# A change to a kernel

A Trainium2 kernel in Tile. Each change is traced through the code before it is run; then its result is given, and at the end why.

## The inputs

From the reference program:

~~~python
D_MODEL = 1024
BATCH = 1
SEQ = 256
DEPTH = 2
GRID_W = 64
CTX_LEN = 256
NORM_EPS = 1e-6
N_BRANCH = 3
D_BRANCH = D_MODEL
D_RNN = D_BRANCH
LRU_BLOCKS = 8
LRU_BLOCK_W = D_RNN // LRU_BLOCKS
LRU_C = 8.0
RNN_CONV = 4
D_HYENA = D_BRANCH
HYENA_ORDER = 2
HYENA_SHORT = 3
HYENA_BANDS = 16
HYENA_EMB = 2 * HYENA_BANDS + 1
HYENA_FFN = 64
HYENA_MIN_DECAY = 3.07
HYENA_MAX_DECAY = 15.35
D_SSM = D_BRANCH
SSM_HEAD_DIM = 64
SSM_HEADS = D_SSM // SSM_HEAD_DIM
SSM_GROUPS = 2
SSM_STATE = 128
SSM_CONV = 4
SSM_CHUNK = 128
D_XBC = D_SSM + 2 * SSM_GROUPS * SSM_STATE
D_FF = -(-8 * D_MODEL // (3 * 256)) * 256
IN_SIZES = (D_RNN, D_RNN, (HYENA_ORDER + 1) * D_HYENA, D_SSM, D_XBC + 2 * SSM_HEADS, N_BRANCH * D_MODEL)
D_IN = sum(IN_SIZES)
kernel_name = 'hybrid_rglru_hyena_ssd_prefix_block'
~~~

The reference program's inputs, by name, type and shape:

~~~text
x: float32 [1, 256, 1024]
c: float32 [1, 1024]
ctx: float32 [1, 256, 1024]
c_ctx: float32 [1024]
w_mod: float32 [2, 1024, 6144]
b_mod: float32 [2, 6144]
norm_mix: float32 [2, 1024]
norm_ffn: float32 [2, 1024]
w_in: float32 [2, 1024, 10784]
rnn_conv_w: float32 [2, 4, 1024]
rnn_conv_b: float32 [2, 1024]
rnn_gate_a_w: float32 [2, 2, 8, 128, 128]
rnn_gate_a_b: float32 [2, 2, 1024]
rnn_gate_x_w: float32 [2, 2, 8, 128, 128]
rnn_gate_x_b: float32 [2, 2, 1024]
rnn_lambda: float32 [2, 2, 1024]
hy_short_w: float32 [2, 3, 3072]
hy_short_b: float32 [2, 3072]
hy_w1: float32 [2, 33, 64]
hy_b1: float32 [2, 64]
hy_w2: float32 [2, 64, 64]
hy_b2: float32 [2, 64]
hy_w3: float32 [2, 64, 4096]
hy_freq: float32 [2, 64]
hy_decay: float32 [2, 4096]
hy_bias: float32 [2, 2, 1024]
ssm_conv_w: float32 [2, 4, 1536]
ssm_conv_b: float32 [2, 1536]
ssm_a_log: float32 [2, 2, 16]
ssm_dt_bias: float32 [2, 2, 16]
ssm_d: float32 [2, 16]
ssm_norm: float32 [2, 1024]
w_branch: float32 [2, 3, 1024, 1024]
w_out: float32 [2, 1024, 1024]
w_up: float32 [2, 1024, 5632]
w_down: float32 [2, 2816, 1024]
final_norm: float32 [1024]
~~~

## The kernel

This version passes the check below. Parts that the changes do not touch are left out, as marked.

~~~python
import math
from contextlib import ExitStack
import numpy as np
import concourse.bass as bass
import concourse.tile as tile
from concourse import mybir
F32 = mybir.dt.float32
F32R = mybir.dt.float32r
AF = mybir.ActivationFunctionType
ALU = mybir.AluOpType
PSUM = bass.MemoryType.PSUM
DRAM = bass.MemoryType.DRAM
UNIT_LAGS = ((2, 2, 2), (4, 4, 6))
R_LAG = 40
LATE = 3
FILT_LAG = (1, 2)
MODSTEP = 3
PREP_LAG = 8
NB = ((0, 0, 5), (1, 2, 2), (2, 2, 2))
HX = {2: (0,), 4: (1,), 6: (2,)}
P = 128
DEPTH = 2
NEG = -1.0e30
DEBUG = False
SPLIT_LAG = 4
D = 1024
KT = D // P
NTOK = 256
T = 2 * NTOK
GW = 64
GR = NTOK // GW
EPS = 1e-6
NFF = 22
FF_PARTS = ((0, 8), (8, 8), (16, 6))
LRU_C = 8.0
MT_RX, MT_RG, MT_Z, MT_P1, MT_P2, MT_SZ, MT_X, MT_B, MT_C, MT_GT, MT_DT = 0, 8, 16, 24, 32, 40, 48, 56, 58, 60, 84
NMT = 85
COLS = (
# ... lines 39 to 44 left out
COL_OFF = {}
# ... lines 46 to 49 left out
NCOL = _o
TABLES = {AF.Exp: "exp", AF.Tanh: "exp", AF.Sigmoid: "sigmoid", AF.Sqrt: "sqrt", AF.Gelu_apprx_tanh: "gelu",
          AF.Silu: "silu", AF.Sin: "sin"}
class Flow:
    def __init__(self, blk):
        self.b = blk
        self.tiles = []
        self.pos = self.ndma = self.nsplit = 0
        self.gens = []
        self.res = {}
        self.raw = {}
        self.split = {}
        self.held = set()
    def add(self, key, src, spans, n, kt=KT, need=None):
        self.tiles.append((key, src, spans, n, kt, need))
    def spawn(self, gen):
        self.gens.append([gen, 0])
        return gen
    def mark(self, key, val=True):
        self.res[key] = val
# ... lines 70 to 94 left out
    def gens_step(self):
        for g in list(self.gens):
            w = g[1]
            if isinstance(w, int):
                if w > 1:
                    g[1] = w - 1
                    continue
            elif w not in self.res:
                continue
            while True:
                if not isinstance(w, int):
                    val = self.res[w]
                else:
                    val = None
                if w in self.held:
                    self.held.discard(w)
                try:
                    w = g[0].send(val)
                except StopIteration:
                    self.gens.remove(g)
                    break
                w = 1 if w is None else w
                g[1] = w
                if isinstance(w, int) or w not in self.res:
                    break
    def busy(self, gens):
        live = [g[0] for g in self.gens]
        return any(g in live for g in gens)
    def drain(self, gens):
        n = 0
        if DEBUG:
            print("drain", self.b.l, self.pos, [(g[0].__name__, g[1]) for g in self.gens])
        while self.busy(gens):
            self.gens_step()
            n += 1
            assert n < 1000, [g[1] for g in self.gens]
        if DEBUG:
            print('   steps', n)
# ... lines 133 to 167 left out
    def run(self, key):
        while True:
            k = self.tiles[self.pos][0]
            self.tile()
            if k == key:
                return
class Block:
    def __init__(self, tc, a, out, es):
        self.tc = tc
        self.nc = tc.nc
        self.a = a
        self.out = out
        self.es = es
        self.f = Flow(self)
        self.ring = (3, 2)
        self.l = 0
        self.table, self.before, self.group = None, [], []
    def pool(self, name, bufs=1, space=None, es=None):
        es = es or self.es
        if space is None:
            return es.enter_context(self.tc.tile_pool(name=name, bufs=bufs))
        return es.enter_context(self.tc.tile_pool(name=name, bufs=bufs, space=space))
    @staticmethod
    def t(pool, shape, tag, dt=F32, bufs=None):
        return pool.tile(list(shape), dt, tag=tag, name=tag, bufs=bufs)
    def mm(self, out, lhsT, rhs, start=True, stop=True):
        self.nc.tensor.matmul(out=out, lhsT=lhsT, rhs=rhs, start=start, stop=stop)
    def tr(self, out, in_):
        n = in_.shape[0]
        self.nc.tensor.transpose(out, in_, self.ident[0:n, 0:n])
    def act(self, out, in_, func=AF.Identity, bias=None, scale=None):
        kw = {}
        if bias is not None:
            kw["bias"] = bias
        if scale is not None:
            kw["scale"] = scale
        ins = self.nc.scalar.activation(out=out, in_=in_, func=func, **kw).ins
        table = TABLES.get(func)
        if table is None:
            return
        if table != self.table:
            self.table, self.before, self.group = table, self.group, []
        for name in self.group[:1] or self.before:
            self.tc.add_manual_dep(ins, name,
                                   mybir.DependencyInfo(mybir.DependencyClass.NoSync, mybir.DependencyReason.DATA),
                                   reason="activation table order")
        self.group.append(ins.name)
    def tt(self, out, in0, in1, op, eng=None):
        (eng or self.nc.vector).tensor_tensor(out=out, in0=in0, in1=in1, op=op)
    def stt(self, out, in0, scalar, in1, op0, op1):
        self.nc.vector.scalar_tensor_tensor(out=out, in0=in0, scalar=scalar, in1=in1, op0=op0, op1=op1)
    def ts(self, out, in0, s1, op0, s2=None, op1=None):
        if op1 is None:
            self.nc.vector.tensor_scalar(out=out, in0=in0, scalar1=s1, scalar2=None, op0=op0)
        else:
            self.nc.vector.tensor_scalar(out=out, in0=in0, scalar1=s1, scalar2=s2, op0=op0, op1=op1)
    def col(self, name, i=0, n=1, rows=P):
        o, w = COL_OFF[name]
        return self.pp[:rows, o + i:o + i + n]
    def pc(self):
        return self.t(self.ps_c, [P, T], "c")
    def setup(self):
        nc, a, t = self.nc, self.a, self.t
        self.cp = self.pool("cp")
        self.base = self.pool("base")
        self.ps_mm = self.pool("ps_mm", 3, PSUM)
        self.ps_a = self.pool("ps_a", 2, PSUM)
        self.ps_b = self.pool("ps_b", 1, PSUM)
        self.ps_c = self.pool("ps_c", 2, PSUM)
        self.dram = self.pool("dram", 1, DRAM)
        cp = self.cp
# ... lines 239 to 241 left out
        nc.sync.dma_start(out=ident, in_=a["ident"])
        ones = t(cp, [P, P], "ones")
        nc.vector.memset(ones, 1.0)
        epsc = t(cp, [P, 1], "epsc")
        nc.vector.memset(epsc, EPS)
        self.ident, self.ones, self.epsc = ident, ones, epsc
        silc = t(cp, [P, KT, 32], "silc")
        nc.vector.memset(silc, 0.0)
        self.act(silc[:, :, 0:2].rearrange("p k s -> p s k"), cs.rearrange("p (s k) -> p s k", s=2), AF.Silu)
        self.silc = silc
        misc = t(cp, [P, 4], "misc")
        nc.gpsimd.dma_start(out=misc, in_=a["misc"])
        self.tneg = misc[:, 0:2]
        self.maska = misc[:, 2:3]
        identr = t(cp, [P, P], "identr", F32R)
# ... lines 257 to 259 left out
        for l in range(DEPTH):
            pp = t(cp, [P, NCOL], f"pp{l}")
            nc.gpsimd.dma_start(out=pp, in_=a["cols"][l])
            modt = t(cp, [P, 6, KT, 2], f"modt{l}")
            self.pps.append(pp)
            self.modts.append(modt)
    def add_in(self, mt, key, lo=0, perm=False):
        spans = [(lo, T)]
# ... lines 268 to 270 left out
        for s, e in spans:
            cm = perm and s >= NTOK
            def pick(name, s=s, e=e, cm=cm):
                def f(k):
                    v = getattr(self, name)[:, k, s:e]
                    return v.rearrange("p (r w) -> p w r", r=GR) if cm else v
                return f
            view = (lambda o: o.rearrange("p (w r) -> p w r", r=GR)) if cm else (lambda o: o)
            out.append((s - lo, e - lo, view, pick("hhi"), pick("hlo")))
        self.f.add(key, self.a["w_in"][self.l, mt], out, T - lo)
    def add_plain(self, key, src, n, rhi, rlo, kt=KT, need=None, cut=False):
        spans = [(0, n, lambda o: o, rhi, rlo)]
        if cut and n > NTOK:
            spans = [(s, s + NTOK, lambda o: o, lambda k, s=s: rhi(k)[:, s:s + NTOK], lambda k, s=s: rlo(k)[:, s:s + NTOK])
                     for s in range(0, n, NTOK)]
        self.f.add(key, src, spans, n, kt, need)
    def mods(self, l, qs):
        todo = [(q, k) for q in qs for k in range(KT)]
        sts = []
        def load(i):
            if i < len(todo):
                st = self.t(self.wm, [P, KT * P], "wm", bufs=self.nwm)
                self.wmq.dma_start(out=st, in_=self.a["w_mod"][l, todo[i][0], todo[i][1]])
                sts.append(st)
        ahead = self.nwm - 1
        for i in range(ahead):
            load(i)
        yield 2 * self.modstep
        for i, (q, k) in enumerate(todo):
            load(i + ahead)
            if k == 0:
                ps = self.t(self.ps_b, [P, T], "b")
            for j in range(4):
                self.mm(ps[32 * j:32 * j + 32, 0:256], self.silc[:, k], sts[i][:, 256 * j:256 * j + 256],
                        start=(k == 0), stop=(k == KT - 1))
            yield self.modstep
            if k == KT - 1:
                row = self.t(self.base, [P, 256], "btmp", bufs=3)
                self.act(row, ps[:, 0:256])
                yield self.modstep
                pt = self.t(self.ps_b, [P, T], "b")
                for h in range(2):
                    self.tr(pt[:, h * P:h * P + P], row[:, h * P:h * P + P])
                o, _ = COL_OFF["b_mod"]
                bm = self.pps[l][:, o + q * KT:o + q * KT + KT]
                for h in range(2):
                    src = pt[:, h * P:h * P + P].rearrange("p (j s) -> p j s", j=4)[:, :, 0:2]
                    dst = self.modts[l][:, q].rearrange("p (j h) s -> p h j s", h=2)[:, h]
                    b = bm.rearrange("p (j h) -> p h j", h=2)[:, h].unsqueeze(2).to_broadcast([P, 4, 2])
                    self.tt(dst, src, b, ALU.add)
    def rms_r(self, sq_sum, n, f=1.0, keep=True):
        nb = n // P
        ps = self.pc()
        for b in range(nb):
            self.mm(ps[:, b:b + 1], sq_sum[:, b * P:b * P + P], self.ones[:, 0:1])
        rc = self.t(self.base, [P, 4], "rc")
        self.act(rc[:, 0:nb], ps[:, 0:nb], AF.Sqrt, bias=self.epsc, scale=f / D)
        self.nc.vector.reciprocal(out=rc[:, 0:nb], in_=rc[:, 0:nb])
        ps = self.pc()
        for b in range(nb):
            self.mm(ps[:, b * P:b * P + P], rc[:, b:b + 1].to_broadcast([P, P]), self.ident)
        if not keep:
            return ps
# ... lines 334 to 336 left out
    def sqrt_table(self):
        self.act(self.t(self.base, [P, 1], "dummy"), self.epsc, AF.Sqrt)
    def sq_acc(self, acc, k, xs, s0=0):
        for s, x in enumerate(xs, s0):
            sl = slice(s * NTOK, s * NTOK + NTOK)
            if k == 0:
                self.act(acc[:, sl], x, AF.Square)
            else:
                sq = self.t(self.base, [P, T], "btmp", bufs=3)
                self.act(sq[:, sl], x, AF.Square)
                self.tt(acc[:, sl], acc[:, sl], sq[:, sl], ALU.add)
    def g_sumsq(self, x, acc):
        yield 6
        for k in range(KT):
            self.sq_acc(acc, k, [x[0][:, k], x[1][:, k]])
            yield 1
    def g_norm(self, l, xs, mi, acc, qsh, wname, out, wait=None):
# ... lines 354 to 358 left out
        am = self.t(self.base, [P, KT, 2], "am")
        w = self.pps[l][:, o:o + KT].unsqueeze(2).to_broadcast([P, KT, 2])
        self.stt(am, mod[:, qsh + 1], 1.0, w, ALU.add, ALU.mult)
        if not wait:
# ... lines 363 to 379 left out
    def softplus_cols(self, sc, x, out):
        ab, e, s, s2, p = sc
        self.act(ab, x, AF.Abs)
        self.act(e, ab, AF.Exp, scale=-1.0)
        self.ts(s, e, 2.0, ALU.add)
        self.nc.vector.reciprocal(out=s, in_=s)
# ... lines 386 to 393 left out
    def silu2(self, out, x):
        n = x.shape[-1]
        th = self.t(self.ssd_pool, [P, T], "th")
        self.act(th[:, 0:n], x, AF.Tanh, scale=0.5)
        self.stt(out, th[:, 0:n], 1.0, x, ALU.add, ALU.mult)
    def conv(self, u, ps, w0, wstep, wname, bcol, taps):
        c = lambda k: self.col(wname, w0 + k * wstep)
        self.act(u, ps, AF.Identity, bias=bcol, scale=c(taps[0][0]))
        uv = u.rearrange("p (s n) -> p s n", n=NTOK)
        pv = ps.rearrange("p (s n) -> p s n", n=NTOK)
        for k, sh in taps[1:]:
            if sh < 0:
                o, i = uv[:, :, -sh:], pv[:, :, 0:NTOK + sh]
            else:
                o, i = uv[:, :, 0:NTOK - sh], pv[:, :, sh:]
            self.stt(o, i, c(k), o, ALU.mult, ALU.add)
    TAPS4 = ((2, 0), (1, -1), (0, -2), (3, 1))
    TAPS3 = ((1, 0), (0, -1), (2, 1))
    def ssd_start(self, last):
# ... lines 413 to 416 left out
        reset = self.rt("u0", 64)
        nc.gpsimd.dma_start(out=reset, in_=a["reset"])
        self.reset = reset
        mst = self.rt("u1", cols=2 * P + 32)
        nc.gpsimd.dma_start(out=mst, in_=a["masksel"])
        self.maskr = t(pl, [P, 2, P], "maskr", F32R)
        self.sel = t(pl, [P, 32], "sel", F32R)
        self.mst = mst
        av = t(pl, [P, 64], "av")
        nc.gpsimd.dma_start(out=av, in_=a["a_log"][self.l].partition_broadcast(P))
        self.av = av
        dsk = t(pl, [P, 16], "dsk")
        nc.gpsimd.dma_start(out=dsk, in_=a["ssm_d"][self.l].partition_broadcast(P))
        self.dsk = dsk
        self.btok = t(pl, [P, 2, 4, P], "btok")
# ... lines 432 to 435 left out
        if not last:
            y.append(t(self.base, [P, KT, NTOK], "yl"))
        self.ys = y
    def g_prep(self):
        nc = self.nc
        yield PREP_LAG
        self.act(self.av, self.av, AF.Exp)
        self.f.mark(("avok", self.l))
        yield PREP_LAG
# ... lines 445 to 452 left out
    def rt(self, tag, rows=P, cols=T):
        return self.t(self.rg_pool, [P, T], tag)[0:rows, 0:cols]
    def g_dt(self):
# ... lines 456 to 470 left out
        dta = h[6].rearrange("p (c h) -> p c h", c=4)
        self.stt(dta, dtt, -1.0, self.av.unsqueeze(1).to_broadcast([P, 4, 64]), ALU.mult, ALU.mult)
        yield 4
        pt2 = self.pc()
        for c in range(4):
            self.tr(pt2[0:64, c * P:c * P + P], dta[:, c])
        acum = self.rt("w1", 64)
        nc.vector.tensor_tensor_scan(out=acum[0:32], data0=self.reset[0:32], data1=pt2[0:32], initial=0.0,
                                     op0=ALU.mult, op1=ALU.add)
# ... lines 480 to 490 left out
        pe = self.pc()
        self.mm(pe[:, 0:256], self.ones[0:64, :], dg.rearrange("p c h -> p (c h)"))
        pa = self.pc()
        for c in range(4):
            self.tr(pa[:, c * 64:c * 64 + 64], acum[:, c * P:c * P + P])
        dec = t(pl, [P, 4, 64], "dec")
        self.act(dec.rearrange("p c h -> p (c h)"), pe[:, 0:256], AF.Exp)
        aend = h[9].rearrange("p (c h) -> p c h", c=4)
        self.act(aend.rearrange("p c h -> p (c h)"), pe[:, 0:256])
        pav = pa[:, 0:256].rearrange("p (c h) -> p c h", c=4)
        ea = t(pl, [P, 4, 64], "ea")
        self.act(ea, pav, AF.Exp)
        nega = t(pl, [P, 4, 64], "nega")
        self.act(nega, pav, AF.Identity, scale=-1.0)
        yield 1
        wst = t(pl, [P, 4, 64], "wstt")
        self.tt(wst, aend, nega, ALU.add)
        self.act(wst, wst, AF.Exp)
        self.tt(wst, wst, dtt, ALU.mult)
        self.dtt, self.stk, self.dec, self.ea, self.nega, self.wst = dtt, stk, dec, ea, nega, wst
        self.f.mark(("dtok", self.l))
    def g_bc(self, g):
# ... lines 513 to 525 left out
        self.silu2(cc, cc)
        self.act(self.btok[:, g].rearrange("p c n -> p (c n)"), pt, scale=0.25)
        yield 3
        pt = self.pc()
        for c in self.yc:
            o = c * P - y0
            self.mm(pt[:, o:o + P], b[:, c * P:c * P + P], cc[:, o:o + P])
        self.act(self.cb[:, g], pt[:, 0:ny], scale=0.25)
        self.ct[g] = cc
        self.f.mark(("bcok", self.l, g))
    def g_x(self, j):
# ... lines 537 to 548 left out
        for c in range(4):
            self.tr(pt[:, c * P:c * P + P], xc[:, c * P:c * P + P])
        self.act(self.xt[g][:, :, jj * P:jj * P + P], pt.rearrange("p (c n) -> p c n", c=4), scale=0.5)
        self.f.mark(("xok", self.l, j))
    def g_z(self, j):
        if j > 1:
            yield ("gdone", self.l, j - 2)
        ps = yield ("Z", j)
        zs = self.t(self.ssd_pool, [P, self.ny], "zs", bufs=2)
        self.silu2(zs, ps[:, 0:self.ny])
        self.f.mark(("zok", self.l, j), zs)
    def g_states(self, g):
# ... lines 561 to 568 left out
        hd = lambda v: v.rearrange("p (h e) -> p h e", h=8)
        sc = lambda v, c, d: v[:, c, d * 32 + g * 8:d * 32 + g * 8 + 8].unsqueeze(2).to_broadcast([P, 8, 64])
        yi = t(pl, [P, len(yc), 512], "yi")
        self.yi[g] = yi
        order = ((0, 1, 2, 3), (1, 0, 3, 2))
        xw = {}
        def weigh(n):
            for d in range(2):
                c = order[d][n]
                x = t(pl, [P, 512], "xw", bufs=2)
                self.tt(hd(x), hd(xt[:, c]), sc(self.wst, c, d), ALU.mult, eng=nc.gpsimd)
                xw[d] = x
        weigh(0)
        dk = self.dsk[:, 8 * g:8 * g + 8].unsqueeze(2).to_broadcast([P, 8, 64])
        for c in yc:
            self.tt(hd(yi[:, c - yc[0]]), hd(xt[:, c]), dk, ALU.mult, eng=nc.gpsimd)
        yield 2
        h = [None, None]
        for n in range(4):
            for d in range(2):
                c = order[d][n]
                if n and c in yc:
                    pin = self.pc()
                    self.mm(pin, self.ct[g][:, c * P - y0:c * P - y0 + P], h[d])
                    tmp = t(pl, [P, 512], "yt")
                    self.tt(hd(tmp), hd(pin), sc(self.ea, c, d), ALU.mult)
# ... lines 595 to 597 left out
                pst = self.pc()
                self.mm(pst, self.btok[:, g, c], xw[d])
                if n == 0:
                    h[d] = t(pl, [P, 512], f"h{d}")
# ... lines 602 to 610 left out
    def g_heads(self, g):
# ... lines 612 to 617 left out
        em, py, xd = {}, {}, {}
        def weigh(jj, d):
            x = t(pl, [P, nyc, P], "xd", bufs=3)
            h = d * 32 + 8 * g + 2 * jj
            self.tt(x.rearrange("p c (h e) -> p c h e", h=2),
                    xt[:, yc[0]:, jj * P:jj * P + P].rearrange("p c (h e) -> p c h e", h=2),
                    self.dtt[:, yc[0]:, h:h + 2].unsqueeze(3).to_broadcast([P, nyc, 2, 64]), ALU.mult,
                    eng=self.nc.gpsimd)
            xd[jj, d] = x
        weigh(0, 0)
        for i in range(len(units) + 2):
            if i >= 2:
                jj, e, d = units[i - 2]
                if e == 0 and d == 0:
                    p = t(self.ps_b, [P, T], "b")
                    py[jj] = p
                    for c in range(nyc):
                        self.mm(p[:, c * P:c * P + P], yi[:, c, jj * P:jj * P + P], self.ident, start=(c == 0), stop=False)
                m = em.pop(i - 2)
                for c in range(nyc):
                    self.mm(py[jj][e * 64:e * 64 + 64, c * P:c * P + P], xd[jj, d][:, c, e * 64:e * 64 + 64],
                            m[:, c * P:c * P + P], start=False, stop=(d == 1 and c == nyc - 1))
                if e == 1 and d == 1:
                    zs = yield ("zok", self.l, 4 * g + jj)
                    self.gate(4 * g + jj, py[jj], zs)
                    self.f.mark(("gdone", self.l, 4 * g + jj))
            if i < len(units):
                jj, e, d = units[i]
                if e == 0 and d == 0:
                    weigh(jj, 1)
                if e == 0 and d == 1 and jj < 3:
                    weigh(jj + 1, 0)
                h = 2 * (4 * g + jj) + e
                hx = d * 32 + h
                pr = t(self.ps_a, [P, T], "a")
                ix = d * 16 + h
                self.mm(pr[:, 0:ny], self.sel[:, ix:ix + 1].to_broadcast([P, P]), self.stk[:, y0:T],
                        start=True, stop=False)
                self.mm(pr[:, 0:ny].rearrange("p (c n) -> p c n", n=P), self.identr,
                        self.maskr[:, d].unsqueeze(1).to_broadcast([P, nyc, P]), start=False, stop=True)
                m = t(pl, [P, ny], "em", bufs=3)
                em[i] = m
                for c in yc:
                    o = c * P - y0
                    self.act(m[:, o:o + P], pr[:, o:o + P], AF.Exp, bias=self.nega[:, c, hx:hx + 1])
            if 1 <= i <= len(units):
                m = em[i - 1]
# ... lines 665 to 667 left out
    def gate(self, j, yt, zs):
        ys = []
        for s0 in range(0, self.ny, NTOK):
# ... lines 671 to 675 left out
            else:
                self.tt(y, tin, zin, ALU.mult)
            ys.append(y)
        self.sq_acc(self.yacc, j, ys)
        if j == KT - 1:
# ... lines 681 to 694 left out
    def g_lru(self, last, yout):
        nc, t, pl, l = self.nc, self.t, self.rg_pool, self.l
        gp = nc.gpsimd
        y0 = NTOK if last else 0
        n = T - y0
        for pr in range(KT // 2):
            js = (2 * pr, 2 * pr + 1)
            gws, us = [], []
            for e, j in enumerate(js):
                gw = t(pl, [P, 4, P], f"gw{e}")
                gp.dma_start(out=gw, in_=self.a["gate_w"][l, j])
                gws.append(gw)
            for e, j in enumerate(js):
                ps = yield ("rx", j)
                u = self.rt(f"u{e}")
                self.conv(u, ps, j, KT, "rnn_conv_w", self.col("rnn_conv_b", j), self.TAPS4)
                us.append(u)
            yield 2
            rr, ii, aa = [], [], []
            for e, j in enumerate(js):
                r = t(pl, [P, 2, T], f"r{e}")
                i = t(pl, [P, 2, T], f"i{e}")
                for d in range(2):
                    for g, out, name in ((0, r, "rnn_gate_a_b"), (2, i, "rnn_gate_x_b")):
                        ps = self.pc()
                        self.mm(ps, gws[e][:, g + d], us[e])
                        self.act(out[:, d], ps, AF.Sigmoid, bias=self.col(name, d * KT + j))
                rr.append(r)
                ii.append(i)
            yield 1
            for e in range(2):
                self.tt(ii[e], ii[e], us[e].unsqueeze(1).to_broadcast([P, 2, T]), ALU.mult, eng=gp)
            for e, j in enumerate(js):
                av = [self.rt(f"w{e}"), None]
                for d in (1, 0):
# ... lines 730 to 732 left out
                    a = av[1 - d]
                    self.act(a, rr[e][:, d], AF.Exp, scale=self.c8[:, q:q + 1])
                    self.act(rr[e][:, d], rr[e][:, d], AF.Tanh, scale=self.ch[:, q:q + 1])
                    yield 1
                aa.append((av[1], av[0]))
            pgs = []
            for j in js:
                ps = yield ("rg", j)
                pgs.append(ps)
            gls = []
            for e in range(2):
                gl = t(pl, [P, n], "gl", bufs=2)
                self.act(gl, pgs[e][:, 0:n], AF.Gelu_apprx_tanh)
                gls.append(gl)
            for e in range(2):
                self.act(rr[e], rr[e], AF.Sqrt)
# ... lines 749 to 754 left out
                yield 1
                h, av = r[:, 0], aa[e][0]
                nc.vector.tensor_tensor_scan(out=h, data0=av, data1=i[:, 0], initial=0.0, op0=ALU.mult, op1=ALU.add)
                h, av = r[:, 1], aa[e][1]
                for s in range(2):
                    sl = slice(s * NTOK, s * NTOK + NTOK)
                    ini = 0.0 if s == 0 else h[:, 0:1]
                    nc.vector.tensor_tensor_scan(out=h[:, sl][:, ::-1], data0=av[:, sl][:, ::-1],
                                                 data1=i[:, 1, sl][:, ::-1], initial=ini, op0=ALU.mult, op1=ALU.add)
                self.tt(r[:, 0, y0:T], r[:, 0, y0:T], r[:, 1, y0:T], ALU.add, eng=gp)
                yield 1
                self.tt(gls[e], gls[e], r[:, 0, y0:T], ALU.mult)
                gp.dma_start(out=yout[j][:, 0:n], in_=gls[e])
    def g_hy_start(self):
        nc, a, t, pl = self.nc, self.a, self.t, self.hy_pool
        inv = t(pl, [P, 4, P], "inv")
        nc.gpsimd.dma_start(out=inv, in_=a["inv"])
        fst = t(pl, [P, 4, P], "t1")
        nc.gpsimd.dma_start(out=fst, in_=a["fwd"])
        fhi = t(pl, [P, 4, P], "fhi", F32R)
        flo = t(pl, [P, 4, P], "flo", F32R)
        self.inv, self.fhi, self.flo = inv, fhi, flo
        self.ks = {}
        for i in range(4):
            self.load_ks(i // 2, i % 2)
        yield 5
        self.act(fhi, fst)
        self.tt(flo, fst, fhi.bitcast(F32), ALU.subtract)
        self.f.mark(("fok", self.l))
    def sin_rr(self, x, q, outs):
        big = 12582912.0
        self.ts(q, x, 1.0 / (2.0 * math.pi), ALU.mult)
        self.ts(q, q, big, ALU.add)
        self.ts(q, q, big, ALU.subtract)
        for c in (6.28125, 1.93500518798828125e-3, 3.0199159819567529e-7):
            self.stt(x, q, -c, x, ALU.mult, ALU.add)
        lim = 3.1415925
        self.ts(x, x, lim, ALU.min, -lim, ALU.max)
        for o in outs:
            self.act(o, x, AF.Sin)
    def g_filters(self, l, fp, sets):
        nc, a, t = self.nc, self.a, self.t
        col = lambda name: self.pps[l][:64, COL_OFF[name][0]:COL_OFF[name][0] + 1]
        emb = t(fp, [33, NTOK], "emb")
        self.wmq.dma_start(out=emb, in_=a["emb"])
        w1 = t(fp, [33, 64], "w1")
        self.wmq.dma_start(out=w1, in_=a["hy_w1"][l])
        w2 = t(fp, [64, 64], "w2")
        self.wmq.dma_start(out=w2, in_=a["hy_w2"][l])
        kbas = t(fp, [P, 5, P], "kbas")
        nc.gpsimd.dma_start(out=kbas, in_=a["kbas"])
        h2 = t(fp, [P, 2, NTOK], "h2")
        fr = col("hy_freq")
        x, q, h1 = (sets[0][0][i][0:64, 0:NTOK] for i in range(3))
        ps = self.pc()
        self.mm(ps[0:64, 0:NTOK], w1, emb)
        self.ts(x, ps[0:64, 0:NTOK], col("hy_b1"), ALU.add, fr, ALU.mult)
        yield 2 * FILT_LAG[l]
        self.sin_rr(x, q, [h1])
        yield 2 * FILT_LAG[l]
        ps = self.pc()
        self.mm(ps[0:64, 0:NTOK], w2, h1)
        self.ts(x, ps[0:64, 0:NTOK], col("hy_b2"), ALU.add, fr, ALU.mult)
        nc.vector.memset(h2, 0.0)
        yield 2 * FILT_LAG[l]
        self.sin_rr(x, q, [h2[0:64, 0], h2[64:128, 1]])
        yield 2 * FILT_LAG[l]
        def work(i):
            for jp in range(i, KT // 2, len(sets)):
                if i:
                    yield 1
                yield from self.filt(l, jp, fp, kbas, h2, *sets[i])
        self.fgens = [self.f.spawn(work(i)) for i in range(len(sets))]
    def slots(self):
        w = [self.t(self.base, [P, KT, T], tag) for tag in ("hhi", "hlo")]
        return [w[i // KT][:, i % KT] for i in range(11)], w[1][:, 3:KT], self.ps_c, "c"
    def filt(self, l, jp, fp, kbas, h2, sl, ks, pool, ptag):
        nc, t = self.nc, self.t
        fs = FILT_LAG[l]
        gp = nc.gpsimd
        pc = lambda: t(pool, [P, T], ptag)
        hv = {(ti, d): sl[2 * ti + d] for ti in range(2) for d in range(2)}
        acc, s0, dcs = sl[4], sl[5], sl[6:8]
        dcy, w3 = sl[8:10], sl[10]
        q = gp
        q.dma_start(out=w3, in_=self.a["hy_w3"][l, jp])
        for d in range(2):
            src = self.a["hy_decay"][l, jp, d * 512:d * 512 + 512]
            if l:
                q.dma_start(out=dcy[d], in_=src.partition_broadcast(P))
            else:
                q.dma_start(out=dcy[d][0:1], in_=src.unsqueeze(0))
        yield 2 * fs
        for n, (d, ti) in enumerate(((0, 0), (0, 1), (1, 0), (1, 1))):
            dc = dcs[n % 2]
            if l == 0 and ti == 0:
                pd = pc()
                self.mm(pd, self.ones[0:1], dcy[d][0:1])
                self.act(dcy[d], pd)
            self.act(dc, dcy[d], AF.Exp, scale=self.tneg[:, ti:ti + 1])
            ps = pc()
            self.mm(ps, h2[:, d, ti * P:ti * P + P], w3)
            h = hv[ti, d]
            if ti == 0:
                self.stt(h, ps, self.maska, dc, ALU.mult, ALU.mult)
            else:
                self.tt(h, ps, dc, ALU.mult)
            yield fs
            if n == 0:
                self.act(acc, h, AF.Abs)
            else:
                self.act(dc, h, AF.Abs)
                self.tt(acc, acc, dc, ALU.add)
        a0, a1, b0, b1 = hv[0, 0], hv[0, 1], hv[1, 0], hv[1, 1]
        s1, d0, d1 = dcs[0], dcs[1], b0
        self.tt(s0, a0, a1, ALU.add)
        self.tt(d0, a0, a1, ALU.subtract, eng=gp)
        self.tt(s1, b0, b1, ALU.add)
        self.tt(d1, b0, b1, ALU.subtract, eng=gp)
        yield fs
        pt = pc()
        for b in range(4):
            self.mm(pt[:, b:b + 1], acc[:, b * P:b * P + P], self.ones[:, 0:1])
            self.mm(pt[:, 4 + b:5 + b], w3[:, b * P:b * P + P], h2[:, 0, 0:1])
        kc = self.kcol[l][:, jp]
        inv, cb, k0 = kc[:, 0:4], kc[:, 4:8], kc[:, 8:12]
        self.act(k0, pt[:, 4:8])
        self.act(inv, pt[:, 4:8], AF.Abs)
        self.tt(inv, inv, pt[:, 0:4], ALU.add)
        nc.vector.reciprocal(out=inv, in_=inv)
        self.tt(cb, inv, k0, ALU.mult)
        o, _ = COL_OFF["hy_bias"]
        hb = self.pps[l][:, o:o + 2 * KT].rearrange("p (o j) -> p o j", o=2)[:, :, 2 * jp:2 * jp + 2]
        self.tt(cb.rearrange("p (o j) -> p o j", o=2), cb.rearrange("p (o j) -> p o j", o=2), hb, ALU.add)
        sp, sm, dm, dp = a0, s0, a1, b0
        self.tt(sp, s0, s1, ALU.add)
        self.tt(sm, s0, s1, ALU.subtract)
        self.tt(dm, d0, d1, ALU.subtract, eng=gp)
        self.tt(dp, d0, d1, ALU.add, eng=gp)
        yield 2 * fs
        for n, src in enumerate((sp, sm, sp, dm, dp)):
            ps = pc()
            self.mm(ps, kbas[:, n], src)
            self.act(ks[:, n], ps)
            yield fs
        q.dma_start(out=self.kd[l, jp], in_=ks)
    def load_ks(self, jp, o):
        k = self.t(self.hy_pool, [P, 5, 256], f"ks{o}", bufs=2)
        self.nc.gpsimd.dma_start(out=k, in_=self.kd[self.l, jp][:, :, o * 256:o * 256 + 256])
        self.ks[jp, o] = k
    def g_part(self, u, n, js, w):
        t, pl = self.t, self.hp_pool
# ... lines 907 to 917 left out
    def spawn_parts(self, u, js, w):
        for n in range(3):
            self.f.spawn(self.g_part(u, n, js, w))
    def g_unit(self, u, js, un, jp, yout, last):
        nc, t, pl = self.nc, self.t, self.hy_pool
        yl = UNIT_LAGS[last]
        rev = slice(NTOK - 1, P - 1, -1)
        w = NTOK if last else T
        if u or not last:
            self.spawn_parts(u, js, w)
        nb = 2 if last else 1
# ... lines 929 to 932 left out
        for o in range(2):
# ... lines 934 to 945 left out
            yield ("fok", self.l)
            fc = t(self.ps_a, [P, 2, 256], "a")
            fs = t(self.ps_a, [P, 2, 256], "a")
            for f, grp, b, src in ((fc, 0, 0, 0), (fc, 1, 1, 1), (fs, 0, 2, 1), (fs, 1, 3, 0)):
                self.mm(f[:, grp], self.fhi[:, b], th[:, src], start=True, stop=False)
                self.mm(f[:, grp], self.fhi[:, b], tl[:, src], start=False, stop=False)
                self.mm(f[:, grp], self.flo[:, b], th[:, src], start=False, stop=True)
            ks = self.ks[jp, o]
            def kv(sl):
                if last:
                    return ks[:, sl]
                return ks[:, sl, un * P:un * P + P].unsqueeze(2).to_broadcast([P, 2, 2, P])
            def fv(f):
                return f if last else f.rearrange("p g (s c) -> p g s c", s=2)
# ... lines 960 to 971 left out
            self.tt(qq, qq, t2, ALU.subtract)
            if (last or un == 1) and jp + 2 < KT // 2:
                self.load_ks(jp + 2, o)
            p = yield ("part", self.l, u, o + 1)
            yield yl[2]
            uv = t(self.ps_b, [P, 2, 2, P], "b")
            for s in range(2):
                c = slice(s * P, s * P + P)
                self.mm(uv[:, 0, s], pp[:, 0, c], self.inv[:, 0], start=True, stop=False)
                self.mm(uv[:, 0, s], qq[:, 1, c], self.inv[:, 3], start=False, stop=True)
                self.mm(uv[:, 1, s], pp[:, 1, c], self.inv[:, 1], start=True, stop=False)
                self.mm(uv[:, 1, s], qq[:, 0, c], self.inv[:, 2], start=False, stop=True)
            inv, cb = self.kcol[self.l][:, jp, 0:4], self.kcol[self.l][:, jp, 4:8]
            vs = pp[:, 0].rearrange("p (s n) -> p s n", s=2)
            g = t(pl, [P, 2, NTOK], "t1")
            for sp, ti in spans:
                iv, cv = inv[:, o * 2 + ti:o * 2 + ti + 1], cb[:, o * 2 + ti:o * 2 + ti + 1]
                self.act(vs[:, sp], uv[:, 1, sp], AF.Identity, scale=iv)
                self.stt(g[:, sp, 0:P], z[:, sp, 0:P], cv, vs[:, sp], ALU.mult, ALU.add)
                self.stt(g[:, sp, rev], z[:, sp, rev], cv, vs[:, sp], ALU.mult, ALU.subtract)
                self.stt(g[:, sp, 0:P], uv[:, 0, sp], iv, g[:, sp, 0:P], ALU.mult, ALU.add)
                self.stt(g[:, sp, rev], uv[:, 0, sp], iv, g[:, sp, rev], ALU.mult, ALU.add)
            if last and o:
                self.tt(yout[:, js[0]:js[0] + 2], p, g, ALU.mult)
            else:
# ... lines 997 to 1001 left out
        if not last:
            nc.gpsimd.dma_start(out=yout[js[0]], in_=z.rearrange("p s n -> p (s n)"))
    def g_split(self, b, yd, n):
        t = self.t
        def tiles():
            bufs = 1 if n > NTOK else 2
            self.sb[b] = tuple(t(self.sp_pool, [P, KT, n], tag, F32R, bufs=bufs) for tag in ("shi", "slo"))
            return self.sb[b]
        if b == 2:
# ... lines 1011 to 1024 left out
            if n > NTOK:
                self.m.append(t(self.base, [P, KT, NTOK], "yl"))
        else:
            ys = []
            def load(j):
                if b and n <= NTOK:
                    ys.append(yd[:, j])
                    return
                y = t(self.sp_pool, [P, n], "yld", bufs=3 if n > NTOK else 2)
                self.nc.gpsimd.dma_start(out=y, in_=yd[j][:, 0:n])
                ys.append(y)
            if b:
                yield ("split", self.l, 0)
# ... lines 1038 to 1040 left out
            yield ("splitgo", self.l, b)
            yield R_LAG if n <= NTOK and not b else 1
            shi, slo = tiles()
            for j in range(KT):
# ... lines 1045 to 1051 left out
    def g_branch(self, b, n):
        t = self.t
        gs = {}
        def gates():
            for j in range(KT):
                ps = yield ("gt", b, j)
                gs[j] = t(self.base, [P, T], "btmp", bufs=3)[:, 0:n]
                self.act(gs[j], ps[:, 0:n], AF.Tanh, scale=0.5)
        self.gate_gen = self.f.spawn(gates())
        for j in range(KT):
# ... lines 1062 to 1074 left out
    def split_m(self, j):
        a = self.t(self.v_pool, [P, T], "vh", F32R, bufs=11)
        b = self.t(self.v_pool, [P, T], "vl", F32R, bufs=11)
        for s, m in enumerate(self.m):
            sl = slice(s * NTOK, s * NTOK + NTOK)
            self.act(a[:, sl], m[:, j], scale=0.5)
            self.stt(b[:, sl], m[:, j], 0.5, a[:, sl].bitcast(F32), ALU.mult, ALU.subtract)
        self.mh.append(a)
        self.ml.append(b)
    @staticmethod
    def by_stream(key, ns):
        if ns == 1:
            return [(key + (j,), j, (0,)) for j in range(KT)]
        j0 = KT - LATE
        return [(key + (j,), j, range(ns)) for j in range(j0)] + [(key + (j, s), j, (s,)) for s in range(ns) for j in range(j0, KT)]
    def residual(self, ps, xin, x, q, mi, j, ss, acc):
        for s in ss:
            o = s * NTOK if len(ss) > 1 else 0
            self.stt(x[s][:, j], ps[:, o:o + NTOK], self.modt[:, q, j, mi[s]:mi[s] + 1], xin[s], ALU.mult, ALU.add)
        if acc is not None:
            self.sq_acc(acc, j, [x[s][:, j] for s in ss], ss[0])
            if j == KT - 1:
                for s in ss:
                    self.f.mark((("sum", self.l, q), s))
    def g_out(self, xprev, xnew, mi, acc):
        xp = {}
        for key, j, ss in self.by_stream(("wo",), len(xnew)):
            if j not in xp:
                xp[j] = xprev(j)
            if j == 4 and ss[0] == 0:
                self.sqrt_table()
            ps = yield key
            self.residual(ps, xp[j], xnew, 2, mi, j, ss, acc)
# ... lines 1108 to 1120 left out
    def g_down(self, x, mi, acc):
        for i in range(len(FF_PARTS)):
            end = i == len(FF_PARTS) - 1
            for key, j, ss in self.by_stream(("dn", i), len(x) if end else 1):
                if not end:
                    ss = range(len(x))
                if end and j == 2:
                    self.sqrt_table()
                ps = yield key
                self.residual(ps, [xx[:, j] for xx in x], x, 5, mi, j, ss, acc if end else None)
    def plan(self, last):
# ... lines 1132 to 1134 left out
        X = lambda j: self.add_in(MT_X + j, ("X", j), perm=True)
        Z = lambda j: self.add_in(MT_SZ + j, ("Z", j), lo=y0)
        H = lambda i, j: self.add_in(MT_Z + 8 * i + j, ("hy", i, j), lo=y0)
        RX = lambda j: self.add_in(MT_RX + j, ("rx", j))
        RG = lambda j: self.add_in(MT_RG + j, ("rg", j), lo=y0)
        GT = lambda b, j: self.add_in(MT_GT + b * KT + j, ("gt", b, j), lo=y0)
        WB = lambda b, j: self.add_plain(("wb", b, j), a["w_branch"][l, b, j], n, lambda k: self.sb[b][0][:, k],
# ... lines 1142 to 1158 left out
        def s_branch(j):
            WB(2, j)
            if j + 2 < KT:
                GT(2, j + 2)
        def sr_branch():
            for j in range(KT):
                s_branch(j)
                yield
            GT(0, 0)
            for j in range(KT):
                if j + 1 < KT:
                    GT(0, j + 1)
                WB(0, j)
                yield
# ... lines 1173 to 1186 left out
        for b in (1,) if last else (0, 1):
            GT(b, 0)
            for j in range(KT):
                if j + 1 < KT:
                    GT(b, j + 1)
                WB(b, j)
        def add_streams(key, src, hi, lo, kt, ns):
            for ky, j, ss in self.by_stream(key, ns):
                w = n if ns == 1 else len(ss) * NTOK
                o = ss[0] * NTOK
                self.add_plain(ky, src(j), w, lambda k, o=o, w=w: hi(k)[:, o:o + w], lambda k, o=o, w=w: lo(k)[:, o:o + w], kt)
        add_streams(("wo",), lambda j: a["w_out"][l, j], lambda k: self.mh[k], lambda k: self.ml[k], KT, n // NTOK)
        def up(i):
            for w, s in ((0, "ug"), (1, "uu")):
                self.add_plain((s, i), a["w_up"][l, w, i], n, lambda k: self.fhi2[:, k, 0:n], lambda k: self.flo2[:, k, 0:n], cut=i == 0)
        nup = 0
        for i, (k0, nk) in enumerate(FF_PARTS):
            while nup < min(k0 + nk + 1, NFF):
                up(nup)
                nup += 1
            add_streams(("dn", i), lambda j, k0=k0, nk=nk: a["w_down"][l, j][:, k0:k0 + nk],
                        lambda k, k0=k0: self.vh[k0 + k], lambda k, k0=k0: self.vl[k0 + k], nk,
                        n // NTOK if i == len(FF_PARTS) - 1 else 1)
    def h_tiles(self):
        self.hhi, self.hlo = (self.t(self.base, [P, KT, T], tag, F32R) for tag in ("hhi", "hlo"))
        return self.hhi, self.hlo
    def run(self):
        nc, t, f = self.nc, self.t, self.f
        self.setup()
        x = [t(self.base, [P, KT, NTOK], "yc"), t(self.base, [P, KT, NTOK], "yl")]
        yr = [t(self.dram, [P, T], f"yr{j}") for j in range(KT)]
        yh = [t(self.dram, [P, T], f"yh{j}") for j in range(KT)]
        self.kd = {(l, jp): t(self.dram, [P, 5, T], f"kd{l}{jp}") for l in range(DEPTH) for jp in range(KT // 2)}
        self.kcol = [t(self.cp, [P, KT // 2, 12], f"kcol{l}") for l in range(DEPTH)]
        acc = t(self.base, [P, T], "nacc")
        self.wp = self.pool("wp")
        for l in range(DEPTH):
            self.l = l
            last = l == DEPTH - 1
            self.pp, self.modt = self.pps[l], self.modts[l]
            f.res.clear()
            self.plan(last)
            y0 = NTOK if last else 0
            n = T - y0
            mi = (1,) if last else (0, 1)
            with ExitStack() as ls:
                self.ring = (4, 3) if last else (4, 2)
                if last:
                    self.wx = self.pool("wx", es=ls)
                st = ExitStack()
                if l == 0:
                    self.wm = self.pool("wm0", es=st)
                    self.nwm, self.wmq, self.modstep = 9, nc.sync, 1
                    fp = self.pool("fl0", es=st)
                    sets = []
                    for i in range(2):
                        w = t(fp, [P, 2 * KT, T], f"w{i}")
                        sets.append(([w[:, k] for k in range(11)], w[:, 11:]) + ((self.ps_a, "a"), (self.ps_c, "c"))[i])
                    f.spawn(self.g_filters(0, fp, sets))
                    f.gens_step()
                    g = f.spawn(self.mods(0, (1, 0)))
                    f.gens_step()
                    for s in range(2):
                        nc.sync.dma_start(out=x[s], in_=self.a["x"][s])
                    sq = f.spawn(self.g_sumsq(x, acc))
                    f.drain([g, sq])
                f.prefetch()
                if l == 0:
                    f.spawn(self.g_norm(0, x, (0, 1), acc, 0, "norm_mix", self.h_tiles))
                f.drain([g[0] for g in f.gens])
                f.drain(self.fgens)
                st.close()
                self.sb, self.mh, self.ml, self.vh, self.vl = {}, [], [], {}, {}
                if last:
                    self.hp_pool = self.pool("hp", es=ls)
                with self.tc.tile_pool(name=f"ssd{l}", bufs=1) as self.ssd_pool, \
                        self.tc.tile_pool(name=f"rg{l}", bufs=1) as self.rg_pool:
                    self.ssd_start(last)
                    f.spawn(self.g_prep())
                    f.spawn(self.g_dt())
                    for g in range(2):
                        f.spawn(self.g_bc(g))
                    for j in range(KT):
                        f.spawn(self.g_x(j))
                    for j in range(KT):
                        f.spawn(self.g_z(j))
                    for g in range(2):
                        f.spawn(self.g_states(g))
                        f.spawn(self.g_heads(g))
                    f.spawn(self.g_lru(last, yr))
                    br = f.spawn(self.g_branch(2, n))
                    if last:
                        self.spawn_parts(0, (0, 1), n)
                    f.tile(2)
                    f.run(("gt", 2, 1))
                    f.drain([g[0] for g in f.gens if g[0] not in (br, self.gate_gen)])
                self.sp_pool = self.pool(f"sp{l}", es=ls)
                if last:
                    yh = t(self.sp_pool, [P, KT, NTOK], "yh")
                with self.tc.tile_pool(name=f"hy{l}", bufs=1) as self.hy_pool:
                    if not last:
                        self.hp_pool = self.hy_pool
                    f.spawn(self.g_split(2, None, n))
# ... lines 1290 to 1302 left out
                self.wm = self.v_pool
                self.nwm, self.wmq, self.modstep = 3, nc.gpsimd, 2
                md = None
                if not last:
# ... lines 1307 to 1312 left out
                for b in (1,) if last else (0, 1):
                    f.spawn(self.g_branch(b, n))
                    f.run(("wb", b, 7))
                    if not last and b == 0:
                        f.mark(("splitgo", l, 1))
                f.drain([g[0] for g in f.gens if g[0] is not md])
                def xprev(j):
                    if last:
                        return [x[1][:, j]]
                    b = t(self.sp_pool, [P, n], "yld", bufs=3)
                    for s in range(2):
                        nc.gpsimd.dma_start(out=b[:, s * NTOK:s * NTOK + NTOK], in_=self.a["x"][s, :, j])
                    return [b[:, 0:NTOK], b[:, NTOK:T]]
                if last:
# ... lines 1327 to 1332 left out
                def h2_tiles():
                    self.fhi2, self.flo2 = (t(self.sp_pool, [P, KT, n], tag, F32R, bufs=bufs) for tag in ("shi", "slo"))
                    return self.fhi2, self.flo2
# ... lines 1336 to 1345 left out
                if not last:
                    f.tile(2)
# ... lines 1348 to 1358 left out
def build(tc, a, out):
    with ExitStack() as es:
        Block(tc, a, out, es).run()
def _consts():
# ... lines 1363 to 1381 left out
    kq[0, 0] = 1.0
    kbas = np.stack([kce, kco, kq, kse, kso], 1)
    f4 = np.float32
    n = NTOK
# ... lines 1386 to 1401 left out
    for h in range(16):
        for d in range(2):
            masksel[32 * d + h, 2 * P + 16 * d + h] = 1.0
            masksel[64 + 32 * d + h, 2 * P + 16 * d + h] = 1.0
    reset = np.ones((64, T), f4)
    reset[0:32, ::P] = 0.0
    reset[32:64, P - 1::P] = 0.0
    return {"ident": np.eye(P, dtype=f4), "fwd": fwd.astype(f4), "inv": inv.astype(f4), "kbas": kbas.astype(f4),
            "emb": np.ascontiguousarray(emb[tok].T), "misc": misc, "masksel": masksel, "reset": reset}
def layout(inp):
    g = {k: np.asarray(v) for k, v in inp.items()}
    def chan(v):
        v = v.reshape(-1, v.shape[-1] // P, P)
        return v.reshape(-1, P).T
    def tiles(w):
        k, m = w.shape
        return np.ascontiguousarray(w.reshape(k // P, P, m // P, P).transpose(2, 1, 0, 3))
    def row_col(v):
        c = np.zeros((P, 1), np.float32)
        c[:v.shape[0], 0] = v
        return c
# ... lines 1423 to 1438 left out
    a["hy_w2"] = g["hy_w2"]
    a["hy_w3"] = np.ascontiguousarray(
        g["hy_w3"].reshape(DEPTH, 64, 2, 2, 4, 256).transpose(0, 4, 2, 1, 3, 5).reshape(DEPTH, 4, P, 512))
    a["hy_decay"] = np.ascontiguousarray(
        g["hy_decay"].reshape(DEPTH, 2, 2, 4, 256).transpose(0, 3, 1, 2, 4).reshape(DEPTH, 4, 1024))
    al = np.zeros((DEPTH, 64), np.float32)
    al[:, 0:16] = g["ssm_a_log"][:, 0]
# ... lines 1446 to 1452 left out
    for l in range(DEPTH):
        c = []
        for name, w in COLS:
            if name in ("hy_b1", "hy_b2", "hy_freq"):
                v = row_col(g[name][l])
            elif name == "dt_bias":
                v = row_col(db[l])
            else:
                v = chan(g[name][l])
            assert v.shape == (P, w), (name, v.shape)
            c.append(v)
        cols.append(np.concatenate(c, 1))
    a["cols"] = np.ascontiguousarray(np.stack(cols))
    a["final_norm"] = np.ascontiguousarray(chan(g["final_norm"]))
    return {k: np.ascontiguousarray(v) for k, v in a.items()}
def kernel(**inputs):
    import concourse.bacc as _bacc
    from concourse.bass_utils import run_bass_kernel_spmd as _run
    arrays = layout(inputs)
    nc = _bacc.Bacc("TRN2", target_bir_lowering=False, num_devices=1)
    a = {k: nc.dram_tensor(f"in_{k}", v.shape, F32, kind="ExternalInput").ap() for k, v in arrays.items()}
    out = nc.dram_tensor("out", (KT, P, NTOK), F32, kind="ExternalOutput").ap()
    with tile.TileContext(nc) as tc:
        build(tc, a, out)
    r = _run(nc, [{f"in_{k}": v for k, v in arrays.items()}], core_ids=[0])
    o = r.results[0]["out"]
    return np.ascontiguousarray(o.reshape(D, NTOK).T).reshape(1, NTOK, D)
~~~

## The check

Each version is built for the chip and then run in the instruction-level simulator with its race detector on. The run must end, and the outputs must be finite and agree with the reference within bounds. A version can fail by a data race, a semaphore race, a deadlock, NaN or inf, wrong values, a read of memory that it has not written, or a refusal by the build. The simulator fills memory that was never written with NaN and refuses most reads of bytes that still belong to an earlier tile. Tile gives a tile its slot at its first write; tiles of one tag take their slots in the order in which the code first writes them, while other ready work may be reordered; a deadlock over slots is found when the kernel is built.

## Change 1, to the kernel above

~~~diff
--- before.py
+++ after.py
@@ -797,12 +797,19 @@
         col = lambda name: self.pps[l][:64, COL_OFF[name][0]:COL_OFF[name][0] + 1]
         emb = t(fp, [33, NTOK], "emb")
         self.wmq.dma_start(out=emb, in_=a["emb"])
-        w1 = t(fp, [33, 64], "w1")
+        if l == 0:
+            for jp in range(KT // 2):
+                r = 32 * (jp // 2)
+                self.wmq.dma_start(out=sets[jp % 2][0][11][r:r + 1], in_=a["hy_decay"][l, jp].unsqueeze(0))
+        w1 = t(fp, [33, 64], "fw1")
         self.wmq.dma_start(out=w1, in_=a["hy_w1"][l])
-        w2 = t(fp, [64, 64], "w2")
+        w2 = t(fp, [64, 64], "fw2")
         self.wmq.dma_start(out=w2, in_=a["hy_w2"][l])
         kbas = t(fp, [P, 5, P], "kbas")
-        nc.gpsimd.dma_start(out=kbas, in_=a["kbas"])
+        self.wmq.dma_start(out=kbas, in_=a["kbas"])
+        if l == 0:
+            for i in range(2):
+                self.wmq.dma_start(out=sets[i][0][10], in_=a["hy_w3"][l, i])
         h2 = t(fp, [P, 2, NTOK], "h2")
         fr = col("hy_freq")
         x, q, h1 = (sets[0][0][i][0:64, 0:NTOK] for i in range(3))
@@ -837,21 +844,22 @@
         acc, s0, dcs = sl[4], sl[5], sl[6:8]
         dcy, w3 = sl[8:10], sl[10]
         q = gp
-        q.dma_start(out=w3, in_=self.a["hy_w3"][l, jp])
+        if l or jp > 1:
+            q.dma_start(out=w3, in_=self.a["hy_w3"][l, jp])
         for d in range(2):
-            src = self.a["hy_decay"][l, jp, d * 512:d * 512 + 512]
             if l:
-                q.dma_start(out=dcy[d], in_=src.partition_broadcast(P))
-            else:
-                q.dma_start(out=dcy[d][0:1], in_=src.unsqueeze(0))
+                q.dma_start(out=dcy[d], in_=self.a["hy_decay"][l, jp, d * 512:d * 512 + 512].partition_broadcast(P))
         yield 2 * fs
         for n, (d, ti) in enumerate(((0, 0), (0, 1), (1, 0), (1, 1))):
             dc = dcs[n % 2]
-            if l == 0 and ti == 0:
+            if l:
+                self.act(dc, dcy[d], AF.Exp, scale=self.tneg[:, ti:ti + 1])
+            elif ti == 0:
                 pd = pc()
-                self.mm(pd, self.ones[0:1], dcy[d][0:1])
-                self.act(dcy[d], pd)
-            self.act(dc, dcy[d], AF.Exp, scale=self.tneg[:, ti:ti + 1])
+                r = 32 * (jp // 2)
+                self.mm(pd, self.ones[r:r + 1], dcy[d][r:r + 1])
+                for i in range(2):
+                    self.act(dcs[i], pd, AF.Exp, scale=self.tneg[:, i:i + 1])
             ps = pc()
             self.mm(ps, h2[:, d, ti * P:ti * P + P], w3)
             h = hv[ti, d]
@@ -1241,7 +1249,7 @@
                     sets = []
                     for i in range(2):
                         w = t(fp, [P, 2 * KT, T], f"w{i}")
-                        sets.append(([w[:, k] for k in range(11)], w[:, 11:]) + ((self.ps_a, "a"), (self.ps_c, "c"))[i])
+                        sets.append(([w[:, k] for k in range(11)] + [w[:, 8:10]], w[:, 11:]) + ((self.ps_a, "a"), (self.ps_c, "c"))[i])
                     f.spawn(self.g_filters(0, fp, sets))
                     f.gens_step()
                     g = f.spawn(self.mods(0, (1, 0)))
~~~

### Trace

1. The diff, hunk by hunk.
 - g_filters, decay rows: for l == 0, four DMAs on `self.wmq` put `hy_decay[0, jp]` into row `r = 32 * (jp // 2)` of `sets[jp % 2][0][11]`.
 - g_filters, tags: "w1" becomes "fw1" and "w2" becomes "fw2".
 - g_filters, queues: kbas moves from gpsimd to `self.wmq`; for l == 0, `hy_w3[0, 0]` and `hy_w3[0, 1]` are loaded into entry 10 of each set.
 - filt, loads: the w3 load is skipped for l == 0 and jp <= 1; the per-half decay load stays only for l > 0.
 - filt, loop: for l == 0 the ones-row matmul uses row r, and two Exp activations read PSUM `pd` directly and fill dcs[0] and dcs[1] when ti == 0.
 - run: each l == 0 set gets a twelfth entry, `w[:, 8:10]`.

2. Which bytes entry 11 covers. The tile is `w = t(fp, [P, 2 * KT, T], f"w{i}")`, so [128, 16, 512]. Entries 0 to 10 are its columns 0 to 10, and entry 11 is `w[:, 8:10]`, the same bytes as entries 8 and 9. In filt, `dcy, w3 = sl[8:10], sl[10]` gives dcy[0] = column 8 and dcy[1] = column 9. The DMA copies 1024 floats: 0 to 511 fall in column 8 and 512 to 1023 in column 9. The removed code took `d * 512:d * 512 + 512` for dcy[d], so the halves match.

3. Which row and set for each jp. `work(i)` runs `range(i, KT // 2, len(sets))`, so set 0 takes jp 0 and 2, and set 1 takes jp 1 and 3. The DMAs write jp 0 to set 0 row 0, jp 1 to set 1 row 0, jp 2 to set 0 row 32, jp 3 to set 1 row 32. The reader computes the same r. All four agree.

4. Do rows for jp 2 and 3 survive the first trip? The old `self.act(dcy[d], pd)` overwrote all 128 partitions of columns 8 and 9; it is gone. The remaining writers in a set are hv in columns 0 to 3, acc in 4, s0 in 5, dcs in 6 and 7, w3 in 10, and ks in 11 to 15. g_filters itself uses x, q, h1 in columns 0 to 2. Nothing writes 8 or 9 after the preload, so row 32 still holds jp 2's decay on the second trip.

5. Shapes of the decay DMA. The destination slice is [1, 2, 512] and the source `.unsqueeze(0)` is [1, 1024]. Element counts agree and both sides are one contiguous run, since columns 8 and 9 adjoin in the partition. Would a builder refuse differing ranks? The Trainium skill does not say; the printed code's own transfers mostly give equal shapes, which settles nothing. This stays a small open risk. The one partition is reached through dim 0 and the later steps stay inside the row, so addressing is proper.

6. The K = 1 matmul at row 32. `self.mm(pd, self.ones[r:r + 1], dcy[d][r:r + 1])` has lhsT [1, 128] and rhs [1, 512], both starting at partition 0 or 32. The Trainium skill's tensor engine page allows operand start partitions of 0, 32, 64 and 96, both operands giving the row tile. Output is 512 fp32, one bank. `ones` is memset over all 128 partitions. Legal.

7. Row tiles and banks. Can the (32, 0) matmul into pd meet a row-0 matmul in the same bank? pd and ps are separate tiles from a two-slot pool, so two live ones are in different banks; a reused slot waits for the readers of its old tile, which followed its matmul. Closed.

8. The dcs contents, by hand for l == 0.
 - n = 0 (d 0, ti 0): dcs[0] = exp(tneg0 * decay0), dcs[1] = exp(tneg1 * decay0). h[0,0] uses dcs[0]. After the yield only acc is written.
 - n = 1 (d 0, ti 1): dc = dcs[1], holding tneg1 with decay0, correct. After the yield, Abs overwrites dcs[1] and acc adds it.
 - n = 2 (d 1, ti 0): both are refilled from decay1. The refill of dcs[1] stands after the acc add in code order, and Tile tracks that write after read. h uses dcs[0]; then Abs overwrites dcs[0] only.
 - n = 3 (d 1, ti 1): dc = dcs[1], still tneg1 with decay1, correct.
 n % 2 equals ti on every trip, so each factor matches the old one.

9. Does the end of jp 0 disturb jp 2? `s1, d0, d1 = dcs[0], dcs[1], b0` reuses dcs as scratch; the next trip refills both after those reads in program order. Fine.

10. ACT reading PSUM with Exp and a [P, 1] scale pointer from `misc` is a legal read. Both readers of pd are on ScalarE, so no cross-engine access to that bank is added. Numerically the identity copy through SBUF is merely dropped.

11. The w3 preload. jp 0 reads `sets[0][0][10]` from hy_w3[0, 0] and jp 1 reads `sets[1][0][10]` from hy_w3[0, 1]; each is [128, 512]. For jp 2 and 3, `l or jp > 1` holds and gpsimd reloads column 10. The last reader of the old w3 is the `pt[:, 4 + b:5 + b]` matmul, earlier in code, so Tile puts a wait there.

12. Slots of tag "w1". Set 1's tile is named "w1" in pool fp with one buffer. The old filter weight also had tag "w1", and the preload now writes set 1's tile before it. Under one tag the small tile would wait for the big one, whose later use depends on the small one through h2. The rename to "fw1" separates them. "w0" has no namesake in the pool. No cycle remains on printed lines.

13. Space: at layer 0 "fw1" adds one small slot of 256 data bytes per partition; "fw2" replaces "w2". The total cannot be formed.

14. Layer 1. Its g_filters call is left out of the printed lines of run. `self.slots()` returns 11 entries, and indices 11 and the preload sit under `if l == 0`, so nothing runs off the list. In filt, `if l:` performs the same Exp from the broadcast dcy as before. wmq was already used there for emb, so the name exists.

15. Queue order at layer 0. The first `gens_step` runs g_filters up to its first yield, issuing these sync DMAs before any "wm" load. Their destinations are fresh tiles, so none can block behind a later consumer. kbas on sync is waited for by a semaphore.

16. Weighing. No fault appears on the printed lines. The riskiest new access is the read of row 32 of columns 8 and 9 for jp 2 and 3; it is closed by the removal of `self.act(dcy[d], pd)` and the matching `r`. The remaining doubt is a build refusal over [1, 2, 512] against [1, 1024]. The forecast is a pass.

Verdict before the run: it passes the check (chance of passing: 80 in 100).

### Result

The version passed the check.

## Why change 1 passed

A near version deadlocked:

~~~text
DeadlockException: Deadlock detected!
Tile sp_nl_11366 (needed by I-11368, InstTensorScalarPtr from kernel.py::221) is waiting for a slot of tag 'sp_nl' (without tag= or offset=, a tile's tag is its name) of pool 'cp' (bufs=1); all of that tag's slots are held by sp_nl_1180.
Tile w1_142 (needed by I-143, InstDMACopy from kernel.py::805) is waiting for a slot of tag 'w1' (without tag= or offset=, a tile's tag is its name) of pool 'fl0' (bufs=1); all of that tag's slots are held by w1_135.
[cut]
~~~

From that version to this one:

~~~diff
--- before.py
+++ after.py
@@ -802,7 +802,7 @@
                 r = 32 * (jp // 2)
                 self.wmq.dma_start(out=sets[jp % 2][0][11][r:r + 1], in_=a["hy_decay"][l, jp].unsqueeze(0))
-        w1 = t(fp, [33, 64], "w1")
+        w1 = t(fp, [33, 64], "fw1")
         self.wmq.dma_start(out=w1, in_=a["hy_w1"][l])
-        w2 = t(fp, [64, 64], "w2")
+        w2 = t(fp, [64, 64], "fw2")
         self.wmq.dma_start(out=w2, in_=a["hy_w2"][l])
         kbas = t(fp, [P, 5, P], "kbas")
~~~

The riskiest point is the slot of tag "w1" in pool fl0. Set 1's big tile comes from `w = t(fp, [P, 2 * KT, T], f"w{i}")`, so with i = 1 its tag is "w1". The added decay DMAs into `sets[jp % 2][0][11]` give it its first write before `self.wmq.dma_start(out=w1, in_=a["hy_w1"][l])`. With the old tag the weight would need a slot that the big tile already holds. The big tile is released only after the filter work on set 1, which reads h2, and h2 comes from the matmul with that weight.

The near version's message shows this: w1_142 waits for the one slot of 'w1', held by w1_135. The renames to "fw1" and "fw2" are all that differs, and "fw1" is the one that breaks the cycle; the sp_nl line is likely only work stuck behind it. Before the change the same shared tag was harmless, because set 1's tile was first written after the weight's matmul had been coded. The rule, stated with the check, is that a slot is given at first write, in code order within a tag.

The preloaded rows also survive. `self.act(dcy[d], pd)` is gone for both halves, and `r = 32 * (jp // 2)` stands in writer and reader alike.

The trace in hindsight. The forecast was right. Step 12 decided it: it named the shared tag and the holder, just as the near version's message prints them, and the dependence through h2, which the message does not print but the code shows. Steps 3, 4 and 8 close the value risks; recounted, sets, rows, columns 8 and 9 and the n % 2 factors agree. The result settles step 5's doubt: the build accepts [1, 2, 512] against [1, 1024]. It also shows that the space left unsummed in step 13 is enough. Step 14 rests partly on left-out lines, since the layer 1 call of g_filters is not printed; the pass covers that call only in the simulator. The chip was not run.

To carry over. When a preload moves a tile's first write earlier, list every tile of the same pool whose tag could equal its tag, including tags built by an f-string, and check whether the earlier holder's release depends on the later one.
